# A change to a kernel

A Trainium2 kernel in Tile. Each change is traced through the code before it is run; then its result is given, and at the end why.

## The inputs

From the reference program:

~~~python
D_MODEL = 1024
BATCH = 1
SEQ = 2048
DEPTH = 1
D_MIX = D_MODEL
GLA_HEADS = 4
GLA_VW = D_MIX // 2
GLA_KW = GLA_VW // 2
GLA_DV = GLA_VW // GLA_HEADS
GLA_DK = GLA_KW // GLA_HEADS
GLA_GATE_RANK = 16
GLA_GATE_NORM = 16.0
GLA_CHUNK = 64
RWKV_VW = D_MIX - GLA_VW
RWKV_HEAD = 64
RWKV_HEADS = RWKV_VW // RWKV_HEAD
DECAY_LORA = 64
AAA_LORA = 64
GATE_LORA = 128
MV_LORA = 32
GN_EPS = 64e-5
D_FF = 128 * ((8 * D_MODEL // 3 + 127) // 128)
CONV_W = 3
NORM_EPS = 1e-6
N_MOD = 6
GLA_COLS = 2 * GLA_KW + 2 * GLA_VW + GLA_GATE_RANK
RWKV_COLS = 3 * RWKV_VW + DECAY_LORA + AAA_LORA + GATE_LORA
IN_COLS = GLA_COLS + RWKV_COLS
kernel_name = 'hybrid_gla_rwkv7_convffn_adaln'
_first_inputs = setup_inputs
_narrow_inputs = setup_inputs
~~~

The reference program's inputs, by name, type and shape:

~~~text
x: float32 [1, 2048, 1024]
c: float32 [1, 1024]
ada_w: float32 [1, 1024, 6144]
ada_b: float32 [1, 6144]
norm_mix_g: float32 [1, 1024]
w_in: float32 [1, 1024, 3344]
w_in_vres: float32 [0, 1024, 32]
gla_gk_up: float32 [1, 16, 256]
gla_gk_b: float32 [1, 256]
gla_norm_g: float32 [1, 128]
rwkv_mu: float32 [1, 1792]
rwkv_mu_vres: float32 [0, 32]
w_lora_up: float32 [1, 64, 512]
w0: float32 [1, 512]
a_lora_up: float32 [1, 64, 512]
a0: float32 [1, 512]
g_lora_up: float32 [1, 128, 512]
v_lora_up: float32 [0, 32, 512]
v0: float32 [0, 512]
k_k: float32 [1, 512]
k_a: float32 [1, 512]
r_k: float32 [1, 8, 64]
gn_g: float32 [1, 512]
gn_b: float32 [1, 512]
w_out: float32 [1, 1024, 1024]
norm_ffn_g: float32 [1, 1024]
ffn_up: float32 [1, 1024, 5632]
ffn_conv_w: float32 [1, 3, 5632]
ffn_conv_b: float32 [1, 5632]
ffn_down: float32 [1, 2816, 1024]
final_g: float32 [1024]
~~~

## The kernel

This version passes the check below. Parts that the changes do not touch are left out, as marked.

~~~python
from contextlib import ExitStack
import numpy as np
import concourse.bass as bass
import concourse.tile as tile
from concourse import mybir
from concourse._compat import with_exitstack
F32 = mybir.dt.float32
F32R = mybir.dt.float32r
BF16 = mybir.dt.bfloat16
U32 = mybir.dt.uint32
AF = mybir.ActivationFunctionType
ALU = mybir.AluOpType
P = 128
D = 1024
KT = 8
NB = 512
CQ = 128
NC_ = 2
NH = 22
DFF = 2816
EPS = 1e-6
GN_EPS = 64e-5
DECAY = float(np.exp(-0.5))
TQ, TK, TV, TG, TZ, TR, TRK, TRV, TWA, TPG = 0, 2, 4, 8, 12, 13, 17, 21, 25, 26
NPROJ = 27
_CL = {}
# ... lines 27 to 31 left out
NCST = _off
def constants():
    c = np.zeros((P, NCST), np.float32)
    def put(name, a):
        o, w = _CL[name]
        a = np.asarray(a, np.float32).reshape(a.shape[0], -1)
        assert a.shape[1] == w
        c[:a.shape[0], o:o + w] = a
    i = np.arange(P)
    j64 = np.arange(64)
    same = (i[:, None] // 64) == (i[None, :] // 64)
    put("ident", np.eye(P))
    put("m64", np.broadcast_to(np.arange(256) % 64 > 0, (P, 256)))
    put("bones", same)
    put("cen", np.eye(P) - same / 64.0)
    put("strict", (i[:, None] % 64) < j64[None, :])
    put("incl", (i[:, None] % 64) <= j64[None, :])
    put("half", np.stack([(i % 32) < 16, (i % 32) >= 16], 1))
    put("inv", ((i % 32) < 16)[:, None] & (np.arange(32)[None, :] >= 16))
    ind = np.zeros((P, 4, 8))
    for j in range(4):
        ind[:64, j, 2 * j] = 1
        ind[64:, j, 2 * j + 1] = 1
    put("ind", ind)
    jj = (i % 64)[:, None]
    ii = j64[None, :]
    ms = [((jj // (2 * s)) == (ii // (2 * s))) & (jj % (2 * s) < s) & (ii % (2 * s) >= s) for s in (32, 16, 8, 4, 2, 1)]
    ms.append(jj == ii)
    put("glam", np.stack(ms, 1))
    t = i[:, None]
    p = i[None, :]
    w = [t > p]
    for s in (64, 32, 16, 8, 4, 2, 1):
        ref = (p // (2 * s)) * 2 * s + s - 1
        left = p % (2 * s) < s
        w.append(np.where(left, (t > p) & (t <= ref), (t > ref) & (t <= p)))
    w.append(t <= p)
    put("wlev", np.stack(w, 1))
    return c
_VL = {}
_off = 0
for _n, _w in (("ada_b", 48), ("norm_mix_g", 8), ("norm_ffn_g", 8), ("gla_norm_g", 1), ("mu", 14),
               ("w0", 4), ("a0", 4), ("k_k", 4), ("k_a", 4), ("r_k", 4), ("gn_g", 4), ("gn_b", 4),
               ("conv_w", 132), ("conv_b", 44), ("final_g", 8), ("zone", 1)):
    _VL[_n] = (_off, _w)
    _off += _w
NVEC = _off
@with_exitstack
def hybrid_kernel(ctx, tc, x, cst, vec, c_row, ada_t, w_in, w_first, w_z, gk_up, wa_up, g_up,
                  w_out, ffn_up, ffn_down, out, T=2048):
    nc = tc.nc
    NBLK = T // NB
    V = nc.vector
    A = nc.scalar
    G = nc.gpsimd
    PE = nc.tensor
    const = ctx.enter_context(tc.tile_pool(name="const", bufs=1))
    dram = ctx.enter_context(tc.tile_pool(name="dram", bufs=1, space=bass.MemoryType.DRAM))
    ph1 = ExitStack()
    psum_s = ctx.enter_context(tc.tile_pool(name="psum_s", bufs=2, space=bass.MemoryType.PSUM))
    pools = {"psum": ph1.enter_context(tc.tile_pool(name="psum1", bufs=2, space=bass.MemoryType.PSUM)), "g": 2}
    def transpose(out, in_):
        PE.transpose(out=out, in_=in_, identity=ident)
    def gbank():
        return pools["psum"].tile([P, 512], F32, name="g_bank", tag="g", bufs=pools["g"])
    def bank(tag):
        own = tag in ("rs", "rj")
        return (psum_s if own else pools["psum"]).tile([P, 512], F32, name=tag + "_bank", tag=tag, bufs=1 if own else 2)
    vt = const.tile([P, NVEC], F32, name="vt")
    nc.sync.dma_start(out=vt, in_=vec)
    def vcol(name, k=0, n=1):
        o, w = _VL[name]
        return vt[:, o + k:o + k + n]
    c0 = _CL["wlev"][0]
    ct = const.tile([P, c0], F32, name="ct")
    def cc(name):
        o, w = _CL[name]
        return ct[:, o:o + w]
    ident = cc("ident")
    mhalf = const.tile([P, 8], F32, name="mhalf")
    V.memset(mhalf, -0.5)
    proj = [[None] * NPROJ for _ in range(NBLK)]
    groups = ((TQ, 2), (TK, 2), (TV, 4), (TG, 4), (TZ, 1), (TR, 4), (TRK, 4), (TRV, 4), (TWA, 1), (TPG, 1))
    pd = [{t0: dram.tile([P, n, NB], F32, name=f"proj_{b}_{t0}") for t0, n in groups} for b in range(NBLK)]
    mixd = [dram.tile([P, 8, NB], F32, name=f"mix_{b}") for b in range(NBLK)]
    x2d = [dram.tile([P, KT, NB], F32, name=f"x2_{b}") for b in range(NBLK)]
    mod = const.tile([P, 48], F32, name="mod")
    rn2 = const.tile([P, NBLK, 4], F32, name="rn2")
    ones1 = const.tile([P, 1], F32, name="ones1")
    V.memset(ones1, 1.0)
    cl = ph1.enter_context(tc.tile_pool(name="cl", bufs=1))
    pools["w"] = ph1.enter_context(tc.tile_pool(name="wp1", bufs=2))
    pools["np"], pools["nst"], pools["nhl"], pools["nev"] = 2, 5, 3, 2
    pools["h"] = ph1.enter_context(tc.tile_pool(name="hp1", bufs=1))
    pools["hb"] = 9
    split_n = [0]
    class Weights:
        def __init__(self, src, split=True, cols=1024):
            n = pools["np"]
            step = 1024 // n
            self.step = step
            self.st, self.hi, self.lo = [], [], []
            for i in range((cols + step - 1) // step):
                w = min(step, cols - i * step)
                t = pools["w"].tile([P, step], F32, name="w_st", tag="wst", bufs=pools["nst"])
                nc.sync.dma_start(out=t[:, 0:w], in_=src[:, i * step:i * step + w])
                self.st.append(t)
                if split:
                    hi = pools["w"].tile([P, step], F32R, name="w_hi", tag="whi", bufs=pools["nhl"])
                    lo = pools["w"].tile([P, step], F32R, name="w_lo", tag="wlo", bufs=pools["nhl"])
                    A.copy(out=hi[:, 0:w], in_=t[:, 0:w])
                    split_n[0] += 1
                    eng = G if split_n[0] % 3 == 0 else V
                    eng.tensor_tensor(out=lo[:, 0:w], in0=t[:, 0:w], in1=hi[:, 0:w].bitcast(F32), op=ALU.subtract)
                    self.hi.append(hi)
                    self.lo.append(lo)
        def cut(self, which, a, n):
            i = a // self.step
            return which[i][:, a - i * self.step:a - i * self.step + n]
        def pair(self, a, n):
            return self.cut(self.hi, a, n), self.cut(self.lo, a, n)
    QB, VB, ON_POOL = 1, 1, (6, 7)
    acc2 = const.tile([P, 96], F32, name="ada_acc")
    def ada_dot(ft):
        ws = Weights(ada_t[ft], split=False).st
        for i in range(2):
            V.scalar_tensor_tensor(out=ws[i], in0=ws[i], scalar=0.5, in1=scr[:, i * NB:(i + 1) * NB], op0=ALU.mult, op1=ALU.mult,
                                   accum_out=acc2[:, i * 48 + ft:i * 48 + ft + 1])
    def ada_rest():
        for ft in range(16, 48):
            ada_dot(ft)
            yield
        V.tensor_tensor(out=mod[:, 16:48], in0=acc2[:, 16:48], in1=acc2[:, 64:96], op=ALU.add)
        V.tensor_tensor(out=mod[:, 16:48], in0=mod[:, 16:48], in1=vcol("ada_b", 16, 32), op=ALU.add)
        V.scalar_tensor_tensor(out=mod[:, 32:40], in0=mod[:, 32:40], scalar=1.0, in1=vcol("norm_ffn_g", 0, 8), op0=ALU.add, op1=ALU.mult)
    def sum_tok(sums):
        ps = gbank()
        for t in range(4):
            PE.matmul(out=ps[:, t:t + 1], lhsT=sums[:, t * P:(t + 1) * P], rhs=ones1, start=True, stop=True)
        return ps
    def rstd_tok(r, ps):
        V.tensor_scalar(out=r, in0=ps[:, 0:4], scalar1=1.0 / D, scalar2=EPS, op0=ALU.mult, op1=ALU.add)
        G.tensor_tensor(out=r, in0=r, in1=mhalf[:, 0:4], op=ALU.pow)
    def spread(np_, r):
        ps = gbank()
        for t in range(4):
            PE.matmul(out=ps[:, t * P:(t + 1) * P], lhsT=r[:, t:t + 1].broadcast_to([P, P]), rhs=ident, start=True, stop=True)
        rb = np_.tile([P, NB], F32, name="rbc", tag="ns", bufs=1)
        A.copy(out=rb, in_=ps)
        return rb
    def add_square(np_, acc, src, first, eng):
        if first:
            A.activation(out=acc, in_=src, func=AF.Square)
        else:
            sq = np_.tile([P, NB], F32, name="x_sq", tag="sq", bufs=1)
            A.activation(out=sq, in_=src, func=AF.Square)
            eng.tensor_tensor(out=acc, in0=acc, in1=sq, op=ALU.add)
    def modulate(np_, src, rb, at, ks, h):
        for k in ks:
            hi, lo = hpair()
            h.append((hi, lo))
            xk = np_.tile([P, NB], F32, name="x_k", tag="xt", bufs=2)
            nc.sync.dma_start(out=xk, in_=src(k))
            V.scalar_tensor_tensor(out=xk, in0=xk, scalar=mod[:, at + 8 + k:at + 9 + k], in1=rb, op0=ALU.mult, op1=ALU.mult)
            A.activation(out=hi, in_=xk, func=AF.Identity, bias=mod[:, at + k:at + k + 1])
            V.scalar_tensor_tensor(out=lo, in0=xk, scalar=mod[:, at + k:at + k + 1], in1=hi.bitcast(F32), op0=ALU.add, op1=ALU.subtract)
    def gemm3(ps, w, h):
        for k in range(KT):
            wh, wl = w.pair(k * P, P)
            hi, lo = h[k]
            PE.matmul(out=ps, lhsT=wh, rhs=hi, start=k == 0, stop=False)
            PE.matmul(out=ps, lhsT=wh, rhs=lo, start=False, stop=False)
            PE.matmul(out=ps, lhsT=wl, rhs=hi, start=False, stop=k == KT - 1)
    ap = ph1.enter_context(tc.tile_pool(name="ap", bufs=2))
    carry = const.tile([P, 14], F32, name="carry")
    G.memset(carry, 0.0)
    omu = const.tile([P, 14], F32, name="omu")
    V.tensor_scalar(out=omu, in0=vcol("mu", 0, 14), scalar1=-1.0, scalar2=1.0, op0=ALU.mult, op1=ALU.add)
    def dst_of(b, t):
        for t0, n in groups:
            if t0 <= t < t0 + n:
                return pd[b][t0][:, t - t0, :]
    def hpair():
        hi = pools["h"].tile([P, NB], F32R, name="h_hi", tag="hhi", bufs=pools["hb"])
        lo = pools["h"].tile([P, NB], F32R, name="h_lo", tag="hlo", bufs=pools["hb"])
        return hi, lo
    ahead = {}
    EXTRA = pools["hb"] - KT
    def stats_a(b):
        src = lambda k: x[k, :, b * NB:(b + 1) * NB]
        acc = ap.tile([P, NB], F32, name="x_ss", tag="ns", bufs=1)
        for k in range(KT):
            xk = ap.tile([P, NB], F32, name="x_k", tag="xt", bufs=2)
            nc.sync.dma_start(out=xk, in_=src(k))
            add_square(ap, acc, xk, k == 0, G)
        r = const.tile([P, 4], F32, name=f"rn1_{b}")
        rstd_tok(r, sum_tok(acc))
        return r
    def stage_a(b, ks):
        src = lambda k: x[k, :, b * NB:(b + 1) * NB]
        if ks[0] == 0:
            ahead[b] = (spread(ap, ahead[b]), [])
        modulate(ap, src, ahead[b][0], 0, ks, ahead[b][1])
    def evacuate(b, t, ps):
        ev = ap.tile([P, NB], F32, name="ev", tag="ev", bufs=pools["nev"])
        if t < TZ:
            A.activation(out=ev, in_=ps, func=AF.Copy, scale=0.125 if t < TK else 1.0)
        else:
            m = t - TR
            A.activation(out=ev, in_=ps, func=AF.Copy, scale=omu[:, m:m + 1])
            V.scalar_tensor_tensor(out=ev[:, 1:NB], in0=ps[:, 0:NB - 1], scalar=vcol("mu", m), in1=ev[:, 1:NB], op0=ALU.mult, op1=ALU.add)
            G.tensor_tensor(out=ev[:, 0:1], in0=ev[:, 0:1], in1=carry[:, m:m + 1], op=ALU.add)
            A.activation(out=carry[:, m:m + 1], in_=ps[:, NB - 1:NB], func=AF.Copy, scale=vcol("mu", m))
        nc.sync.dma_start(out=dst_of(b, t), in_=ev)
    def stage_b(b):
        h = ahead.pop(b)[1]
        order = [TZ] + [t for t in range(8 if b == 0 else 0, TZ)] + [TWA, TPG] + [TR + i for i in range(12)]
        for i_, t in enumerate(order):
            if b + 1 < NBLK:
                if i_ == len(order) - 15:
                    ahead[b + 1] = stats_a(b + 1)
                if i_ == len(order) - 7:
                    stage_a(b + 1, range(0, EXTRA))
                if i_ == len(order) - 1:
                    stage_a(b + 1, range(EXTRA, KT))
            if t == TZ:
                ps = gbank()
                w = Weights(w_z, split=False, cols=KT * 32)
                for i in range(2):
                    for p_ in range(2):
                        for j in range(4):
                            k = 4 * i + j
                            PE.matmul(out=ps[32 * j:32 * j + 32], lhsT=w.cut(w.st, k * 32, 32), rhs=h[k][p_].bitcast(F32),
                                      start=i == 0 and p_ == 0, stop=i == 1 and p_ == 1)
                ev = ap.tile([P, NB], F32, name="ev", tag="ev", bufs=pools["nev"])
                A.activation(out=ev, in_=ps, func=AF.Identity, bias=vcol("zone"))
                nc.sync.dma_start(out=pd[b][TZ][:, 0, :], in_=ev)
                yield
                continue
            ps = gbank()
            gemm3(ps, Weights(w_in[t if t < TZ else t - 1]), h)
            evacuate(b, t, ps)
            yield
    filler, lag = [None], [500]
    def fill(n=1):
        at = tc.cur_priority
        tc.cur_priority = at + lag[0]
        for _ in range(n):
            if filler[0] is not None and next(filler[0], "end") == "end":
                filler[0] = None
        tc.cur_priority = at
    def stage_d(b):
        h = []
        for k in range(KT):
            hi, lo = hpair()
            h.append((hi, lo))
            m = ap.tile([P, NB], F32, name="mx", tag="ev", bufs=pools["nev"])
            nc.sync.dma_start(out=m, in_=mixd[b][:, k, :])
            A.copy(out=hi, in_=m)
            V.tensor_tensor(out=lo, in0=m, in1=hi.bitcast(F32), op=ALU.subtract)
        acc = ap.tile([P, NB], F32, name="x_ss", tag="ns", bufs=1)
        for ft in range(KT):
            ps = gbank()
            gemm3(ps, Weights(w_out[ft]), h)
            xr = ap.tile([P, NB], F32, name="xr", tag="xt", bufs=2)
            nc.sync.dma_start(out=xr, in_=x[ft, :, b * NB:(b + 1) * NB])
            V.scalar_tensor_tensor(out=xr, in0=ps, scalar=mod[:, 16 + ft:17 + ft], in1=xr, op0=ALU.mult, op1=ALU.add)
            add_square(ap, acc, xr, ft == 0, G)
            nc.sync.dma_start(out=x2d[b][:, ft, :], in_=xr)
            yield
        rstd_tok(rn2[:, b], sum_tok(acc))
    cp = ph1.enter_context(tc.tile_pool(name="cp", bufs=1))
    cg = ph1.enter_context(tc.tile_pool(name="cg", bufs=1))
    late = ("rw_sv", "rw_uv", "rw_yq", "s_tmp", "hn_rkrj", "yf0", "yf1", "p1s", "g_up_sb", "rw_v", "rw_pg", "rw_bv", "rw_ec",
            "rw_rbk", "rw_t", "rw_bkt", "rw_mab", "rw_y16", "rw_x32", "rw_z32")
    def ctile(shape, dt, name, tag=None, bufs=1):
        tag = tag or name
        early = tag.startswith("gl_") or tag in ("wlev", "gk_up_sb", "qz", "atf", "atd0", "atd1", "sc_row")
        return (cl if tag in late else cg if early else cp).tile(shape, dt, name=name, tag=tag, bufs=bufs)
    def cst1(shape, name, src=None, dt=F32):
        t = ctile(shape, dt, name)
        if src is not None:
            nc.sync.dma_start(out=t, in_=src)
        return t
    slots = (("rw_bk", 1), ("rw_rbk", 2), ("rw_rbk", 2), ("gl_vg", VB))
    scr = ctile([P, D], F32, name="sc_row")
    nc.sync.dma_start(out=scr, in_=c_row.broadcast_to([P, D]))
    x0 = []
    for i in range(4):
        t_ = ctile([P, 2, NB], F32, name="x0", tag=slots[i][0], bufs=slots[i][1])
        nc.sync.dma_start(out=t_, in_=x[2 * i:2 * i + 2, :, 0:NB].rearrange("k p t -> p k t"))
        x0.append(t_)
    nc.sync.dma_start(out=ct, in_=cst[:, 0:c0])
    th = ctile([P, D], F32, name="sc_th", tag="gl_d", bufs=2)
    A.activation(out=th, in_=scr, func=AF.Tanh, scale=0.5)
    V.scalar_tensor_tensor(out=scr, in0=th, scalar=1.0, in1=scr, op0=ALU.add, op1=ALU.mult)
    ss = ap.tile([P, NB], F32, name="x_ss", tag="ns", bufs=1)
    for i in range(4):
        sq = ctile([P, 2, NB], F32, name="x0_sq", tag="rw_t", bufs=2)
        A.activation(out=sq, in_=x0[i], func=AF.Square)
        if i == 0:
            V.tensor_tensor(out=ss, in0=sq[:, 0], in1=sq[:, 1], op=ALU.add)
        else:
            for j in range(2):
                V.tensor_tensor(out=ss, in0=ss, in1=sq[:, j], op=ALU.add)
    r0 = const.tile([P, 4], F32, name="rn1_0")
    rstd_tok(r0, sum_tok(ss))
    rb = spread(ap, r0)
    b1 = const.tile([P, 8], F32, name="ada_b1")
    V.tensor_scalar(out=b1, in0=vcol("ada_b", 8, 8), scalar1=1.0, scalar2=None, op0=ALU.add)
    banks = [gbank(), gbank()] + [bank(t_) for t_ in ("gl", "gl", "rp", "rp", "rs", "rj")]
    h0 = []
    for k in range(KT):
        for ft in (8 + k, k):
            w = ctile([P, D], F32, name="ada_st", tag=("gl_d", "rw_t")[k % 2], bufs=2)
            nc.sync.dma_start(out=w, in_=ada_t[ft])
            V.scalar_tensor_tensor(out=w, in0=w, scalar=0.5, in1=scr, op0=ALU.mult, op1=ALU.mult, accum_out=acc2[:, ft:ft + 1])
        V.tensor_scalar(out=mod[:, 8 + k:9 + k], in0=acc2[:, 8 + k:9 + k], scalar1=b1[:, k:k + 1], scalar2=vcol("norm_mix_g", k), op0=ALU.add, op1=ALU.mult)
        V.tensor_tensor(out=mod[:, k:k + 1], in0=acc2[:, k:k + 1], in1=vcol("ada_b", k), op=ALU.add)
        xk = x0[k // 2][:, k % 2]
        G.tensor_tensor(out=xk, in0=xk, in1=rb, op=ALU.mult)
        hi, lo = hpair()
        A.activation(out=hi, in_=xk, func=AF.Identity, scale=mod[:, 8 + k:9 + k], bias=mod[:, k:k + 1])
        A.activation(out=xk, in_=xk, func=AF.Identity, scale=mod[:, 8 + k:9 + k], bias=mod[:, k:k + 1])
        V.tensor_tensor(out=lo, in0=xk, in1=hi.bitcast(F32), op=ALU.subtract)
        h0.append((hi, lo))
        w = Weights(w_first[k])
        for j in range(8):
            wh, wl = w.pair(j * P, P)
            PE.matmul(out=banks[j], lhsT=wh, rhs=hi, start=k == 0, stop=False)
            PE.matmul(out=banks[j], lhsT=wh, rhs=lo, start=False, stop=False)
            PE.matmul(out=banks[j], lhsT=wl, rhs=hi, start=False, stop=k == KT - 1)
    for i, t in enumerate((TQ, TK, TV, TV + 2)):
        t_ = ctile([P, 2, NB], F32, name="p0", tag=slots[i][0], bufs=slots[i][1])
        for j in range(2):
            A.activation(out=t_[:, j], in_=banks[2 * i + j], func=AF.Copy, scale=0.125 if t == TQ else 1.0)
        dst = pd[0][min(t, TV)]
        nc.sync.dma_start(out=dst[:, t - min(t, TV):t - min(t, TV) + 2], in_=t_)
    ahead[0] = (rb, h0)
    wa_up = cst1([P, 512], "wa_up", wa_up)
    g_up_sb = cst1([P, 512], "g_up_sb", g_up)
    gk_up_sb = cst1([P, 256], "gk_up_sb", gk_up)
    wlev = cst1([P, 1152], "wlev", dt=F32R)
    for i_ in range(3):
        wtmp = ap.tile([P, 384], F32, name="wtmp", tag="ev", bufs=pools["nev"])
        nc.sync.dma_start(out=wtmp, in_=cst[:, c0 + i_ * 384:c0 + (i_ + 1) * 384])
        A.copy(out=wlev[:, i_ * 384:(i_ + 1) * 384], in_=wtmp)
    w0h = cst1([P, 4], "w0h")
    V.tensor_scalar(out=w0h, in0=vcol("w0", 0, 4), scalar1=0.5, scalar2=None, op0=ALU.mult)
    a0h = cst1([P, 4], "a0h")
    V.tensor_scalar(out=a0h, in0=vcol("a0", 0, 4), scalar1=0.5, scalar2=None, op0=ALU.mult)
    kah = cst1([P, 8], "kah")
    V.tensor_scalar(out=kah[:, 0:4], in0=vcol("k_a", 0, 4), scalar1=0.5, scalar2=None, op0=ALU.mult)
    V.tensor_scalar(out=kah[:, 4:8], in0=vcol("k_a", 0, 4), scalar1=-0.5, scalar2=1.0, op0=ALU.mult, op1=ALU.add)
    gng_h = cst1([P, 1], "gng_h")
    V.tensor_scalar(out=gng_h, in0=vcol("gla_norm_g"), scalar1=0.5, scalar2=None, op0=ALU.mult)
    yfs = [cst1([P, NC_, 4, 64], f"yf{i}") for i in range(2)]
    p1s = cst1([P, 2, 4, 64], "p1s")
# ... lines 390 to 401 left out
    def gla(b, ch):
# ... lines 403 to 411 left out
        ps = bank("gl")
        PE.matmul(out=ps[:, 0:256], lhsT=z, rhs=gk_up_sb, start=True, stop=True)
        ga = ctile([P, 256], F32, name="gl_ga", tag="gl_ga")
        A.activation(out=ga, in_=ps[:, 0:256], func=AF.Abs)
        A.activation(out=ga, in_=ga, func=AF.Exp, scale=-1.0)
        A.activation(out=ga, in_=ga, func=AF.Ln, bias=1.0)
        V.scalar_tensor_tensor(out=ga, in0=ps[:, 0:256], scalar=0.0, in1=ga, op0=ALU.min, op1=ALU.subtract)
        gh = ctile([P, 2, 256], F32R, name="gl_gh", tag="gl_gh")
        A.copy(out=gh[:, 0], in_=ga)
        V.tensor_tensor(out=gh[:, 1], in0=ga, in1=gh[:, 0].bitcast(F32), op=ALU.subtract)
# ... lines 422 to 426 left out
        A.copy(out=vtk, in_=vps.rearrange("p (h d) -> p h d", h=4))
# ... lines 428 to 500 left out
        G.tensor_scalar(out=rn, in0=rn, scalar1=1.0 / 128.0, scalar2=EPS, op0=ALU.mult, op1=ALU.add)
        G.tensor_tensor(out=rn, in0=rn, in1=mhalf[:, 0:4], op=ALU.pow)
        V.tensor_tensor(out=osb, in0=opv, in1=rn.unsqueeze(2).broadcast_to([P, 4, P]), op=ALU.mult)
# ... lines 504 to 507 left out
        A.activation(out=osq, in_=vg[:, 1], func=AF.Tanh, scale=0.5)
        V.scalar_tensor_tensor(out=osq, in0=osq, scalar=1.0, in1=vg[:, 1], op0=ALU.add, op1=ALU.mult)
        V.scalar_tensor_tensor(out=osq, in0=xpv, scalar=gng_h[:, 0:1], in1=osq, op0=ALU.mult, op1=ALU.mult)
        nc.sync.dma_start(out=mixd[b][:, 0:4, cs], in_=osq)
    def qp(name, tag=None):
        return ctile([P, 4, CQ], F32, name=name, tag=tag or name, bufs=1)
    def head_norm(sq, tag, pre):
        ps = bank(tag)
# ... lines 516 to 519 left out
        G.tensor_tensor(out=rk, in0=rk, in1=mhalf, op=ALU.pow)
        rx = ctile([P, 8, 64], F32, name="hn_rx", tag="rw_e" if tag == "rp" else "s_tmp", bufs=1)
        A.copy(out=rx, in_=rk.unsqueeze(2).broadcast_to([P, 8, 64]))
# ... lines 523 to 528 left out
    def rwkv_p(b, q, n):
        cs = slice(q * CQ, (q + 1) * CQ)
        K, R = qp("rw_k"), qp("rw_r")
        VV = ctile([P, 4, CQ], F32, name="rw_v", tag="rw_v", bufs=2)
# ... lines 533 to 540 left out
        A.activation(out=wa[0:64], in_=wa[0:64], func=AF.Tanh)
# ... lines 542 to 549 left out
        G.tensor_scalar(out=lw, in0=lw, scalar1=-0.5 * DECAY, scalar2=-0.5 * DECAY, op0=ALU.mult, op1=ALU.add)
# ... lines 551 to 553 left out
        G.tensor_scalar(out=an, in0=an, scalar1=-0.5, scalar2=-0.5, op0=ALU.mult, op1=ALU.add)
# ... lines 555 to 567 left out
        A.activation(out=e65[:, :, :, 1:65], in_=lw.rearrange("p j (c t) -> p j c t", t=64), func=AF.Exp)
        A.activation(out=lw, in_=lw, func=AF.Exp, scale=-1.0)
        eiv = lw.rearrange("p j (c t) -> p j c t", t=64)
        V.tensor_copy(out=ec, in_=e65[:, :, :, 64])
        V.tensor_tensor(out=kp_, in0=kp_, in1=K, op=ALU.mult)
        G.tensor_tensor(out=an, in0=an, in1=kk, op=ALU.mult)
# ... lines 574 to 577 left out
        T_ = ctile([P, NC_, 4, 3, 64], F32, name="rw_t", tag="rw_t", bufs=2)
# ... lines 579 to 581 left out
        V.tensor_tensor(out=tv[:, 2], in0=rc, in1=e65[:, :, :, 1:65], op=ALU.mult)
# ... lines 583 to 604 left out
        md = dram.tile([2, 8, 4 * 1040], F32, name="inv_a", tag="inv_a", bufs=2)
# ... lines 606 to 616 left out
        ps = bank("rp")
# ... lines 618 to 620 left out
        V.tensor_tensor(out=bv, in0=pv, in1=VV, op=ALU.mult)
# ... lines 622 to 631 left out
    def rwkv_i(p):
# ... lines 633 to 640 left out
        yld = dram.tile([2, 8, 4, 16, 16], F32, name="inv_y", tag="inv_y", bufs=2)
# ... lines 642 to 653 left out
        V.transpose(out=flat(x32), in_=flat(z32))
        ps = bank("rj")
        pv = ps.rearrange("p (a t) -> p a t", t=32)
        for a_ in range(8):
# ... lines 658 to 661 left out
        A.copy(out=qm, in_=pv[:, 0:8])
        ps = bank("rj")
        pv = ps.rearrange("p (a t) -> p a t", t=32)
        for a_ in range(8):
# ... lines 666 to 668 left out
        V.copy_predicated(out=z32, mask=inv_m, data=pv[:, 0:8])
        V.transpose(out=flat(x32), in_=flat(z32))
# ... lines 671 to 676 left out
        ps = bank("rj")
        pv = ps.rearrange("p (a t) -> p a t", t=32)
        for a_ in range(8):
# ... lines 680 to 686 left out
        ps = bank("rj")
        pv = ps.rearrange("p (a t) -> p a t", t=32)
        for a_ in range(8):
# ... lines 690 to 696 left out
    def values(n, c):
        VV = parts[n]["VV"]
        if "sv" not in state:
            state["sv"] = ctile([P, 2, 4, 64], F32, name="rw_sv", tag="rw_sv", bufs=2)
            G.memset(state["sv"][0:64, 0], 0.0)
            G.memset(state["sv"][64:128, 1], 0.0)
        sv = state["sv"]
        uv = ctile([P, 2, 4, 64], F32, name="rw_uv", tag="rw_uv", bufs=2)
        ps = bank("rj")
        pv = ps.rearrange("p (h d) -> p h d", h=8)
        for h in range(4):
# ... lines 708 to 710 left out
        for t_ in (sv, uv):
            A.copy(out=t_[64:128, 0], in_=pv[64:128, 0:4])
            A.copy(out=t_[0:64, 1], in_=pv[0:64, 0:4])
        state["uv"] = uv
    def rwkv_s(n):
# ... lines 716 to 721 left out
        for c in range(NC_):
            sv, uv = state["sv"], state["uv"]
            ps = bank("rs")
            pv = ps.rearrange("p (h d) -> p h d", h=8)
            for h in range(4):
                for par in range(2):
                    PE.matmul(out=pv[par * 64:par * 64 + 64, h, :], lhsT=T_[:, c, h, par, :], rhs=sv[:, par, h, :], start=True, stop=True)
            for par in range(2):
                r = slice(par * 64, par * 64 + 64)
                A.copy(out=p1s[r, par], in_=pv[r, 0:4])
            ps = bank("rs")
            pv = ps.rearrange("p (h d) -> p h d", h=8)
            for h in range(4):
                for par in range(2):
                    PE.matmul(out=pv[par * 64:par * 64 + 64, h, :], lhsT=yf[:, c, h, :], rhs=p1s[:, par, h, :], start=True, stop=True)
            for par in range(2):
                r = slice(par * 64, par * 64 + 64)
                A.copy(out=uv[r, par], in_=pv[r, 0:4])
            fill()
            ps = bank("rs")
            pv = ps.rearrange("p (h d) -> p h d", h=8)
            for h in range(4):
# ... lines 744 to 750 left out
            state["sv"] = svn
            nn, nc_ = (n, 1) if c == 0 else (n + 1, 0)
            if nn < len(units):
                values(nn, nc_)
            ps = bank("rs")
            pv = ps.rearrange("p (h d) -> p h d", h=8)
            for h in range(4):
                for par in range(2):
                    r = slice(par * 64, par * 64 + 64)
                    PE.matmul(out=pv[r, h, :], lhsT=sv[r, par, h, :], rhs=T_[r, c, h, 2, :], start=h == 0, stop=False)
            for h in range(4):
                for par in range(2):
                    r = slice(par * 64, par * 64 + 64)
                    PE.matmul(out=pv[r, h, :], lhsT=uv[:, par, h, :], rhs=rbk[:, c, par, h, :], start=False, stop=h == 3)
            A.copy(out=yq[:, :, c * 64:(c + 1) * 64], in_=pv[:, 0:4])
        if n % 4 != 3:
            rwkv_j(parts[n + 1], n + 1)
        ysq = ctile([P, 4, CQ], F32, name="rw_ysq", tag="s_tmp", bufs=1)
        A.activation(out=ysq, in_=yq, func=AF.Square)
        nx = head_norm(ysq, "rj", lambda o, i: V.tensor_scalar(out=o, in0=i, scalar1=1.0 / 64.0, scalar2=GN_EPS, op0=ALU.mult, op1=ALU.add))
        for j in range(4):
            V.scalar_tensor_tensor(out=yq[:, j], in0=yq[:, j], scalar=vcol("gn_g", j), in1=nx[:, j], op0=ALU.mult, op1=ALU.mult)
            V.scalar_tensor_tensor(out=yq[:, j], in0=yq[:, j], scalar=vcol("gn_b", j), in1=bv[:, j], op0=ALU.add, op1=ALU.add)
        A.activation(out=pg, in_=pg, func=AF.Tanh, scale=0.5)
        G.tensor_scalar(out=pg, in0=pg, scalar1=0.5, scalar2=0.5, op0=ALU.mult, op1=ALU.add)
        ps = bank("rj")
        pv = ps.rearrange("p (j t) -> p j t", j=4)
        for j in range(4):
            PE.matmul(out=pv[:, j, :], lhsT=g_up_sb[:, j * P:(j + 1) * P], rhs=pg, start=True, stop=True)
        V.tensor_tensor(out=yq, in0=pv, in1=yq, op=ALU.mult)
        nc.sync.dma_start(out=mixd[b][:, 4:8, cs], in_=yq)
        if n % 4 == 3 and n + 1 < len(units):
            rwkv_j(parts[n + 1], n + 1)
    filler[0] = stage_b(0)
    fill(100)
    rest = ada_rest()
    units = [(b, q) for b in range(NBLK) for q in range(4)]
    nu = len(units)
    parts = {}
    def spare():
        for b in range(NBLK - 1):
            yield from stage_d(b)
    def boundary(n):
        if n % 4 == 0:
            if n > 0:
                fill(100)
            nb = n // 4 + 1
            if nb == NBLK:
                lag[0] = 2000
            filler[0] = stage_b(nb) if nb < NBLK else spare()
    def prepare(n):
        parts[n] = rwkv_p(*units[n], n)
        rwkv_i(parts[n])
        for _ in range(ADA_N):
            next(rest, None)
    ADA_N = 3
    boundary(0)
    prepare(0)
    rwkv_j(parts[0], 0)
    prepare(1)
    gla(*units[0])
    gla(*units[1])
    for n in range(nu):
        if n + 2 < nu:
            boundary(n + 2)
        rwkv_s(n)
        parts.pop(n)
        if n + 2 < nu:
            prepare(n + 2)
# ... lines 820 to 823 left out
    HB = 2
    pools["psum"] = ctx.enter_context(tc.tile_pool(name="psum2", bufs=6, space=bass.MemoryType.PSUM, reuse_waits="tile"))
    pools["g"] = 6
    lp = ctx.enter_context(tc.tile_pool(name="lp", bufs=1, reuse_waits="tile"))
    ep = ctx.enter_context(tc.tile_pool(name="ep", bufs=2, reuse_waits="tile"))
    pools["w"] = ctx.enter_context(tc.tile_pool(name="wp2", bufs=2, reuse_waits="tile"))
    pools["np"], pools["nst"], pools["nhl"], pools["nev"] = 1, 2, 3, 2
    hps = [ctx.enter_context(tc.tile_pool(name=f"hp2{i}", bufs=8, reuse_waits="tile")) for i in range(2)]
    pools["hb"] = 8
    ap = ctx.enter_context(tc.tile_pool(name="np2", bufs=2, reuse_waits="tile"))
    ccar = lp.tile([P, 2 * NH, 2], F32, name="ccar", bufs=1)
    G.memset(ccar, 0.0)
    o_cw, _ = _VL["conv_w"]
    def conv_tile(t, hs):
        w = Weights(ffn_up[t])
        cvs = []
        for h in hs:
            ps = gbank()
            gemm3(ps, w, h)
            ub = ep.tile([P, NB + 2], F32, name="ub", tag="ub")
            G.tensor_copy(out=ub[:, 0:2], in_=ccar[:, t])
            A.copy(out=ub[:, 2:NB + 2], in_=ps)
            cv = ep.tile([P, NB], F32, name="cv", tag="cv", bufs=4)
            A.activation(out=cv, in_=ps, func=AF.Identity, scale=vt[:, o_cw + 88 + t:o_cw + 89 + t], bias=vcol("conv_b", t))
            V.scalar_tensor_tensor(out=cv, in0=ub[:, 1:NB + 1], scalar=vt[:, o_cw + 44 + t:o_cw + 45 + t], in1=cv, op0=ALU.mult, op1=ALU.add)
            V.scalar_tensor_tensor(out=cv, in0=ub[:, 0:NB], scalar=vt[:, o_cw + t:o_cw + t + 1], in1=cv, op0=ALU.mult, op1=ALU.add)
            G.tensor_copy(out=ccar[:, t], in_=ub[:, NB:NB + 2])
            cvs.append(cv)
        return cvs
    def stage_h(b):
        h = []
        pools["h"] = hps[1 - b % 2]
        modulate(ap, lambda k: x2d[b][:, k, :], spread(ap, rn2[:, b]), 24, range(KT), h)
        return h
    kgroups = ((0, 5), (5, 10), (10, 14), (14, 18), (18, 22))
    def stage_e(e, hs):
        bs_ = range(e * HB, (e + 1) * HB)
        acc = [[lp.tile([P, NB], F32, name="acc", tag="acc", bufs=8 * HB) for _ in range(KT)] for _ in bs_]
        sums = [lp.tile([P, NB], F32, name="x_ss", tag="fs", bufs=HB) for _ in bs_]
        nxt = []
        for k0, k1 in kgroups:
            hid = []
            for j in range(k0, k1):
                cgs = conv_tile(j, hs)
                cvs = conv_tile(NH + j, hs)
                hid.append([])
                for cg, cv in zip(cgs, cvs):
                    th = ep.tile([P, NB], F32, name="th", tag="th")
                    A.activation(out=th, in_=cg, func=AF.Tanh, scale=0.5)
                    V.scalar_tensor_tensor(out=th, in0=th, scalar=1.0, in1=cg, op0=ALU.add, op1=ALU.mult)
                    V.scalar_tensor_tensor(out=th, in0=th, scalar=0.5, in1=cv, op0=ALU.mult, op1=ALU.mult)
                    pl, sfx, nb_ = (ep, "a", 3 * HB) if j - k0 < 3 else (lp, "b", 2 * HB)
                    hh = pl.tile([P, NB], F32R, name="hh", tag="hh" + sfx, bufs=nb_)
                    hl = pl.tile([P, NB], F32R, name="hl", tag="hl" + sfx, bufs=nb_)
                    A.copy(out=hh, in_=th)
                    V.tensor_tensor(out=hl, in0=th, in1=hh.bitcast(F32), op=ALU.subtract)
                    hid[-1].append((hh, hl))
            n = k1 - k0
            last = k1 == NH
            if last and (e + 1) * HB < NBLK:
                pools["h"] = hps[0]
                for _ in stage_d(NBLK - 1):
                    pass
                nxt = [stage_h(b) for b in range((e + 1) * HB, (e + 2) * HB)]
            for ft in range(KT):
                w = Weights(ffn_down[ft][:, k0 * P:k1 * P], cols=n * P)
                for i, b in enumerate(bs_):
                    ps = gbank()
                    for j in range(n):
                        wh, wl = w.pair(j * P, P)
                        hh, hl = hid[j][i]
                        PE.matmul(out=ps, lhsT=wh, rhs=hh, start=j == 0, stop=False)
                        PE.matmul(out=ps, lhsT=wh, rhs=hl, start=False, stop=False)
                        PE.matmul(out=ps, lhsT=wl, rhs=hh, start=False, stop=j == n - 1)
                    a_ = acc[i][ft]
                    if k0 == 0:
                        nc.sync.dma_start(out=a_, in_=x2d[b][:, ft, :])
                    V.scalar_tensor_tensor(out=a_, in0=ps, scalar=mod[:, 40 + ft:41 + ft], in1=a_, op0=ALU.mult, op1=ALU.add)
                    if last:
                        add_square(ap, sums[i], a_, ft == 0, V)
        for i, b in enumerate(bs_):
            r = ep.tile([P, 4], F32, name="rn3", tag="rn3", bufs=2)
            rstd_tok(r, sum_tok(sums[i]))
            rb = spread(ap, r)
            for ft in range(KT):
                a_ = acc[i][ft]
                V.scalar_tensor_tensor(out=a_, in0=a_, scalar=vcol("final_g", ft), in1=rb, op0=ALU.mult, op1=ALU.mult)
                nc.sync.dma_start(out=out[ft, :, b * NB:(b + 1) * NB], in_=a_)
        return nxt
    hs = [stage_h(b) for b in range(HB)]
    for e in range(NBLK // HB):
        hs = stage_e(e, hs)
def layout(inputs):
    f = lambda n: np.asarray(inputs[n])
    ca = np.ascontiguousarray
    def fm(v):
        return np.asarray(v).reshape(-1, P).T
    def col_tiles(w):
        k, n = w.shape
        return ca(w.reshape(k // P, P, n // P, P).transpose(2, 1, 0, 3).reshape(n // P, P, k))
    ada_w, ada_b = f("ada_w")[0], f("ada_b")[0]
    w_in = f("w_in")[0]
    cw = f("ffn_conv_w")[0]
    mu = f("rwkv_mu")[0]
    vec = np.zeros((P, NVEC), np.float32)
    def put(n, a):
        o, w = _VL[n]
        assert a.shape == (P, w), (n, a.shape)
        vec[:, o:o + w] = a
    put("ada_b", fm(ada_b))
    put("norm_mix_g", fm(f("norm_mix_g")[0]))
    put("norm_ffn_g", fm(f("norm_ffn_g")[0]))
    put("gla_norm_g", fm(f("gla_norm_g")[0]))
    put("mu", fm(mu))
    for n in ("w0", "a0", "k_k", "k_a", "gn_g", "gn_b"):
        put(n, fm(f(n)[0]))
    put("r_k", fm(f("r_k")[0].reshape(-1)))
    put("conv_w", np.concatenate([fm(cw[j]) for j in range(3)], 1))
    put("conv_b", fm(f("ffn_conv_b")[0]))
    put("final_g", fm(f("final_g")))
    put("zone", (np.arange(P) == 16)[:, None])
    wz = np.zeros((KT, P, 32), np.float32)
    wz[:, :, 0:16] = w_in[:, 1536:1552].reshape(KT, P, 16)
    gk = np.zeros((4, 32, 256), np.float32)
    gk[:, 0:16] = f("gla_gk_up")[0]
    gk[0, 16] = f("gla_gk_b")[0]
    return {
        "x": ca(f("x")[0].T.reshape(KT, P, -1)),
        "cst": constants(),
        "vec": vec,
        "c_row": ca(f("c")[0:1]),
        "ada_t": ca(ada_w.T.reshape(48, P, D)),
        "w_in": col_tiles(np.concatenate([w_in[:, 0:1536], w_in[:, 1552:]], 1)),
        "w_first": ca(w_in[:, 0:D].reshape(KT, P, D)),
        "w_z": ca(wz.transpose(1, 0, 2).reshape(P, KT * 32)),
        "gk_up": gk.reshape(P, 256),
        "wa_up": np.concatenate([f("w_lora_up")[0], f("a_lora_up")[0]], 0),
        "g_up": ca(f("g_lora_up")[0]),
        "w_out": col_tiles(f("w_out")[0]),
        "ffn_up": col_tiles(f("ffn_up")[0]),
        "ffn_down": col_tiles(f("ffn_down")[0]),
    }
def kernel(**inputs):
    import concourse.bacc as bacc
    from concourse.bass_utils import run_bass_kernel_spmd
    nc = bacc.Bacc("TRN2", target_bir_lowering=False, num_devices=1)
    arrays = layout(inputs)
    args = {n: nc.dram_tensor("in_" + n, a.shape, mybir.dt.from_np(a.dtype), kind="ExternalInput").ap() for n, a in arrays.items()}
    out = nc.dram_tensor("out_0", (KT, P, 2048), F32, kind="ExternalOutput").ap()
    with tile.TileContext(nc, schedule_with_timeline_sim=True) as tc:
        hybrid_kernel(tc, out=out, **args)
    r = run_bass_kernel_spmd(nc, [{"in_" + n: a for n, a in arrays.items()}], core_ids=[0])
    return np.ascontiguousarray(r.results[0]["out_0"].reshape(D, 2048).T).reshape(1, 2048, D)
~~~

## The check

Each version is built for the chip and then run in the instruction-level simulator with its race detector on. The run must end, and the outputs must be finite and agree with the reference within bounds. A version can fail by a data race, a semaphore race, a deadlock, NaN or inf, wrong values, a read of memory that it has not written, or a refusal by the build. The simulator fills memory that was never written with NaN and refuses most reads of bytes that still belong to an earlier tile. Tile gives a tile its slot at its first write; tiles of one tag take their slots in the order in which the code first writes them, while other ready work may be reordered; a deadlock over slots is found when the kernel is built. The race detector takes semaphore waits and drains, with what follows from them, as order. Queue order serves between TensorE's matmuls and transposes, except in the row-tile case below; on another engine it does not order a compute instruction's write after an earlier compute instruction's read, whatever the distance. It also counts as data races, when nothing orders them, two engines on one PSUM bank and 32-partition quadrant, reads included; two matmuls from different row tiles of one tiling mode into one bank and quadrant; and two Pool instructions in which different Q7 cores both read or both write the same 16 partitions, the cores being counted from each operand's start partition. A wait on an engine's compute instruction covers its earlier compute instructions. Most reads of SBUF or PSUM bytes last written under another tensor's name are refused, padding included.

## Change 1, to the kernel above

~~~diff
--- before.py
+++ after.py
@@ -94,6 +94,7 @@
         PE.transpose(out=out, in_=in_, identity=ident)
     def gbank():
         return pools["psum"].tile([P, 512], F32, name="g_bank", tag="g", bufs=pools["g"])
+    pools["norm"] = gbank
     def bank(tag):
         own = tag in ("rs", "rj")
         return (psum_s if own else pools["psum"]).tile([P, 512], F32, name=tag + "_bank", tag=tag, bufs=1 if own else 2)
@@ -165,7 +166,7 @@
         V.tensor_tensor(out=mod[:, 16:48], in0=mod[:, 16:48], in1=vcol("ada_b", 16, 32), op=ALU.add)
         V.scalar_tensor_tensor(out=mod[:, 32:40], in0=mod[:, 32:40], scalar=1.0, in1=vcol("norm_ffn_g", 0, 8), op0=ALU.add, op1=ALU.mult)
     def sum_tok(sums):
-        ps = gbank()
+        ps = pools["norm"]()
         for t in range(4):
             PE.matmul(out=ps[:, t:t + 1], lhsT=sums[:, t * P:(t + 1) * P], rhs=ones1, start=True, stop=True)
         return ps
@@ -173,7 +174,7 @@
         V.tensor_scalar(out=r, in0=ps[:, 0:4], scalar1=1.0 / D, scalar2=EPS, op0=ALU.mult, op1=ALU.add)
         G.tensor_tensor(out=r, in0=r, in1=mhalf[:, 0:4], op=ALU.pow)
     def spread(np_, r):
-        ps = gbank()
+        ps = pools["norm"]()
         for t in range(4):
             PE.matmul(out=ps[:, t * P:(t + 1) * P], lhsT=r[:, t:t + 1].broadcast_to([P, P]), rhs=ident, start=True, stop=True)
         rb = np_.tile([P, NB], F32, name="rbc", tag="ns", bufs=1)
@@ -272,7 +273,7 @@
             gemm3(ps, Weights(w_in[t if t < TZ else t - 1]), h)
             evacuate(b, t, ps)
             yield
-    filler, lag = [None], [500]
+    filler, lag = [None], [1000]
     def fill(n=1):
         at = tc.cur_priority
         tc.cur_priority = at + lag[0]
@@ -280,7 +281,7 @@
             if filler[0] is not None and next(filler[0], "end") == "end":
                 filler[0] = None
         tc.cur_priority = at
-    def stage_d(b):
+    def stage_d(b, acc=None):
         h = []
         for k in range(KT):
             hi, lo = hpair()
@@ -289,7 +290,8 @@
             nc.sync.dma_start(out=m, in_=mixd[b][:, k, :])
             A.copy(out=hi, in_=m)
             V.tensor_tensor(out=lo, in0=m, in1=hi.bitcast(F32), op=ALU.subtract)
-        acc = ap.tile([P, NB], F32, name="x_ss", tag="ns", bufs=1)
+        if acc is None:
+            acc = ap.tile([P, NB], F32, name="x_ss", tag="ns", bufs=1)
         for ft in range(KT):
             ps = gbank()
             gemm3(ps, Weights(w_out[ft]), h)
@@ -796,7 +798,7 @@
                 fill(100)
             nb = n // 4 + 1
             if nb == NBLK:
-                lag[0] = 2000
+                lag[0] = 1000
             filler[0] = stage_b(nb) if nb < NBLK else spare()
     def prepare(n):
         parts[n] = rwkv_p(*units[n], n)
@@ -856,61 +858,95 @@
         modulate(ap, lambda k: x2d[b][:, k, :], spread(ap, rn2[:, b]), 24, range(KT), h)
         return h
     kgroups = ((0, 5), (5, 10), (10, 14), (14, 18), (18, 22))
+    def hidden(j, hs, idx):
+        cgs = conv_tile(j, hs)
+        cvs = conv_tile(NH + j, hs)
+        out_ = []
+        for cg, cv in zip(cgs, cvs):
+            th = ep.tile([P, NB], F32, name="th", tag="th")
+            A.activation(out=th, in_=cg, func=AF.Tanh, scale=0.5)
+            V.scalar_tensor_tensor(out=th, in0=th, scalar=1.0, in1=cg, op0=ALU.add, op1=ALU.mult)
+            V.scalar_tensor_tensor(out=th, in0=th, scalar=0.5, in1=cv, op0=ALU.mult, op1=ALU.mult)
+            pl, sfx, nb_ = (ep, "a", 3 * HB) if idx < 3 else (lp, "b", 2 * HB)
+            hh = pl.tile([P, NB], F32R, name="hh", tag="hh" + sfx, bufs=nb_)
+            hl = pl.tile([P, NB], F32R, name="hl", tag="hl" + sfx, bufs=nb_)
+            A.copy(out=hh, in_=th)
+            V.tensor_tensor(out=hl, in0=th, in1=hh.bitcast(F32), op=ALU.subtract)
+            out_.append((hh, hl))
+        return out_
+    def down(ft, w, n, hid, i, a_, first, b):
+        ps = gbank()
+        for j in range(n):
+            wh, wl = w.pair(j * P, P)
+            hh, hl = hid[j][i]
+            PE.matmul(out=ps, lhsT=wh, rhs=hh, start=j == 0, stop=False)
+            PE.matmul(out=ps, lhsT=wh, rhs=hl, start=False, stop=False)
+            PE.matmul(out=ps, lhsT=wl, rhs=hh, start=False, stop=j == n - 1)
+        if first:
+            nc.sync.dma_start(out=a_, in_=x2d[b][:, ft, :])
+        V.scalar_tensor_tensor(out=a_, in0=ps, scalar=mod[:, 40 + ft:41 + ft], in1=a_, op0=ALU.mult, op1=ALU.add)
+    def finish(b, acc, sums):
+        r = lp.tile([P, 4], F32, name="rn3", tag="rn3", bufs=2)
+        rstd_tok(r, sum_tok(sums))
+        rb = spread(ap, r)
+        for ft in range(KT):
+            a_ = acc[ft]
+            if ft % 3 == 2:
+                G.tensor_tensor(out=a_, in0=a_, in1=rb, op=ALU.mult)
+                A.activation(out=a_, in_=a_, func=AF.Copy, scale=vcol("final_g", ft))
+            else:
+                V.scalar_tensor_tensor(out=a_, in0=a_, scalar=vcol("final_g", ft), in1=rb, op0=ALU.mult, op1=ALU.mult)
+            nc.sync.dma_start(out=out[ft, :, b * NB:(b + 1) * NB], in_=a_)
+    kgroups = ((0, 5), (5, 10), (10, 14), (14, 18), (18, 22))
+    pending = []
     def stage_e(e, hs):
         bs_ = range(e * HB, (e + 1) * HB)
-        acc = [[lp.tile([P, NB], F32, name="acc", tag="acc", bufs=8 * HB) for _ in range(KT)] for _ in bs_]
-        sums = [lp.tile([P, NB], F32, name="x_ss", tag="fs", bufs=HB) for _ in bs_]
+        acc = sums = None
         nxt = []
         for k0, k1 in kgroups:
             hid = []
             for j in range(k0, k1):
-                cgs = conv_tile(j, hs)
-                cvs = conv_tile(NH + j, hs)
-                hid.append([])
-                for cg, cv in zip(cgs, cvs):
-                    th = ep.tile([P, NB], F32, name="th", tag="th")
-                    A.activation(out=th, in_=cg, func=AF.Tanh, scale=0.5)
-                    V.scalar_tensor_tensor(out=th, in0=th, scalar=1.0, in1=cg, op0=ALU.add, op1=ALU.mult)
-                    V.scalar_tensor_tensor(out=th, in0=th, scalar=0.5, in1=cv, op0=ALU.mult, op1=ALU.mult)
-                    pl, sfx, nb_ = (ep, "a", 3 * HB) if j - k0 < 3 else (lp, "b", 2 * HB)
-                    hh = pl.tile([P, NB], F32R, name="hh", tag="hh" + sfx, bufs=nb_)
-                    hl = pl.tile([P, NB], F32R, name="hl", tag="hl" + sfx, bufs=nb_)
-                    A.copy(out=hh, in_=th)
-                    V.tensor_tensor(out=hl, in0=th, in1=hh.bitcast(F32), op=ALU.subtract)
-                    hid[-1].append((hh, hl))
+                hid.append(hidden(j, hs, j - k0))
+                while pending:
+                    finish(*pending.pop(0))
+            if acc is None:
+                acc = [[lp.tile([P, NB], F32, name="acc", tag="acc", bufs=8 * HB) for _ in range(KT)] for _ in bs_]
+                sums = [lp.tile([P, NB], F32, name="x_ss", tag="fs", bufs=HB) for _ in bs_]
             n = k1 - k0
             last = k1 == NH
-            if last and (e + 1) * HB < NBLK:
+            more = last and (e + 1) * HB < NBLK
+            if more:
                 pools["h"] = hps[0]
-                for _ in stage_d(NBLK - 1):
-                    pass
-                nxt = [stage_h(b) for b in range((e + 1) * HB, (e + 2) * HB)]
+                d3 = stage_d(NBLK - 1, lp.tile([P, NB], F32, name="d_ss", tag="hhb", bufs=2 * HB))
+                for _ in range(KT):
+                    next(d3)
+                h2 = stage_h((e + 1) * HB)
+            def weights(ft):
+                return Weights(ffn_down[ft][:, k0 * P:k1 * P], cols=n * P)
+            def one(ft, w, i):
+                down(ft, w, n, hid, i, acc[i][ft], k0 == 0, bs_[i])
+                if last:
+                    add_square(ap, sums[i], acc[i][ft], ft == 0, V)
+            if last and not more:
+                for i in range(HB):
+                    for ft in range(KT):
+                        one(ft, weights(ft), i)
+                    finish(bs_[i], acc[i], sums[i])
+                continue
             for ft in range(KT):
-                w = Weights(ffn_down[ft][:, k0 * P:k1 * P], cols=n * P)
-                for i, b in enumerate(bs_):
-                    ps = gbank()
-                    for j in range(n):
-                        wh, wl = w.pair(j * P, P)
-                        hh, hl = hid[j][i]
-                        PE.matmul(out=ps, lhsT=wh, rhs=hh, start=j == 0, stop=False)
-                        PE.matmul(out=ps, lhsT=wh, rhs=hl, start=False, stop=False)
-                        PE.matmul(out=ps, lhsT=wl, rhs=hh, start=False, stop=j == n - 1)
-                    a_ = acc[i][ft]
-                    if k0 == 0:
-                        nc.sync.dma_start(out=a_, in_=x2d[b][:, ft, :])
-                    V.scalar_tensor_tensor(out=a_, in0=ps, scalar=mod[:, 40 + ft:41 + ft], in1=a_, op0=ALU.mult, op1=ALU.add)
-                    if last:
-                        add_square(ap, sums[i], a_, ft == 0, V)
-        for i, b in enumerate(bs_):
-            r = ep.tile([P, 4], F32, name="rn3", tag="rn3", bufs=2)
-            rstd_tok(r, sum_tok(sums[i]))
-            rb = spread(ap, r)
-            for ft in range(KT):
-                a_ = acc[i][ft]
-                V.scalar_tensor_tensor(out=a_, in0=a_, scalar=vcol("final_g", ft), in1=rb, op0=ALU.mult, op1=ALU.mult)
-                nc.sync.dma_start(out=out[ft, :, b * NB:(b + 1) * NB], in_=a_)
+                w = weights(ft)
+                for i in range(HB):
+                    one(ft, w, i)
+                if more and ft == 1:
+                    for _ in d3:
+                        pass
+                if more and ft == 2:
+                    nxt = [h2, stage_h((e + 1) * HB + 1)]
+        if more:
+            pending.extend((b, acc[i], sums[i]) for i, b in enumerate(bs_))
         return nxt
     hs = [stage_h(b) for b in range(HB)]
+    pools["norm"] = lambda: bank("rj")
     for e in range(NBLK // HB):
         hs = stage_e(e, hs)
 def layout(inputs):
~~~

### Trace

1. The hunks in order:
   - `pools["norm"] = gbank` is a new indirection. `sum_tok` and `spread` take their PSUM tile through it.
   - `lag` becomes 1000 at both places (500 and 2000 before).
   - `stage_d` gains an optional `acc`.
   - The body of `stage_e` is split into `hidden`, `down` and `finish`. `rn3` moves from `ep` to `lp`.
   - `finish` puts every third `ft` on Pool and ScalarE.
   - `stage_e` defers `finish` through `pending`, and creates `acc` and `sums` after the first group's hidden tiles.
   - `d_ss` takes a slot of tag `hhb`. `stage_d(3)` is driven in two parts, and `stage_h(2)` and `stage_h(3)` are separated.
   - The last group of the last pair runs block by block.
   - `pools["norm"]` becomes `bank("rj")` after the first `stage_h` calls.

2. PSUM.
   - `psum_s` stays open through `ctx`, with tags `rs` and `rj` at one buffer each, so 2 banks. `psum2` holds tag `g` with 6. The sum is 8 banks of 2 KiB, unchanged.
   - In phase 1 `pools["norm"]()` calls `gbank`, which looks up `pools["psum"]` at call time, so the tile is the same as before.
   - After the switch, `sum_tok` opens an `rj` tile, writes columns 0 to 3 and returns it. `rstd_tok` reads `ps[:, 0:4]`, exactly the columns written. Only then does `spread` open the next `rj` tile and write columns 0 to 511 in four matmuls before `A.copy(out=rb, in_=ps)`.
   - Does any call hold two `rj` tiles at once? In `finish` the order is `sum_tok`, `rstd_tok`, `spread`, so one at a time. In `stage_h` there is only `spread`. One slot is enough.

3. The accumulation flags in `rj`. `sum_tok` uses `start=True` for four separate columns of one bank. The Trainium skill's PSUM page says such a start clears the bits of the whole bank but not the data. Each column has a single matmul, so nothing accumulates and the values stay. The last printed phase-1 user of `rj` is read by VectorE before its slot can be released. `rwkv_j` is left out.

4. `lag`. `fill` only sets `tc.cur_priority`. Could another priority lead to a slot cycle? First writes within a tag keep code order whatever the priority, and no phase-1 tile or instruction is added. The dependencies and the order of first writes in phase 1 remain those of the version above, which passes. The value alters timing only.

5. The generator split in `stage_e(0)`, last group (18, 22), `n` = 4, `more` true.
   - `for _ in range(KT): next(d3)` makes eight calls. The first builds all eight `hpair`s and `ft` 0; the eighth stops at the `yield` of `ft` 7. No `StopIteration` occurs.
   - `for _ in d3: pass`, at `ft == 1`, executes `rstd_tok(rn2[:, b], sum_tok(acc))` with `b` = 3.
   - `stage_h(3)` is called at `ft == 2`, so `rn2[:, 3]` is written before its `spread` reads it.
   - `stage_h(2)` reads `rn2[:, 2]` and `x2d[2]`, produced by `spare()`, whose range is blocks 0 to 2. The drain of that filler lies in the left-out lines 820 to 823; the old `stage_e` called `stage_h(2)` at the same point.

6. The h slots, eight pairs per pool.
   - Block 0 sits in `hps[1]`, block 1 in `hps[0]`. All `conv_tile` calls of e=0 are finished in code before `d3` starts, so their last readers precede.
   - `d3` takes `hps[0]`, 8 of 8. Its pairs are all obtained before `stage_h(2)` switches `pools["h"]` to `hps[1]`, which then takes 8 of 8.
   - `stage_h(3)` takes `hps[0]` again; the last readers of `d3`'s pairs are the eight `gemm3` calls, already emitted.
   - No tile waits on a later reader.

7. `d_ss` in `hhb`, 4 slots.
   - Group (14, 18) wrote two tiles of `hhb` (idx 3), and its `down` loop is over. Group (18, 22) wrote two and they are still held. `d_ss` is the third live tile.
   - Its first write is the Square of `ft` 0 over the whole [128, 512], so no stale or NaN byte is read. F32 and F32R elements both fill 2048 bytes per partition.
   - Its last reader is `sum_tok` at `ft == 1`, before e=1 needs four `hhb` slots at idx 3 and 4. It serves as an F32 `lhsT` with F32 `ones1`, as the earlier `x_ss` did.

8. Tag `ns`, one slot in the new `ap`. With `d_ss` moved away, it holds only `rbc` tiles: `stage_h(2)`, `stage_h(3)`, `finish(0)`, `finish(1)`, and the two finishes of e=1. Would leaving `stage_d`'s sum there have blocked? That would put `x_ss` live across `stage_h(2)`; the argument `acc` avoids exactly this, since `if acc is None` skips the `ns` tile.

9. The deferred `finish`.
   - `pending` receives (0, acc[0], sums[0]) and (1, ...). In e=1, after `hidden(0, ...)`, the `while` empties it. The 16 `acc` slots of e=0 are read out by DMA there.
   - New `acc` tiles are created later and first written by `nc.sync.dma_start(out=a_, in_=x2d[b][:, ft, :])` with `first` true. The 2 `fs` slots: the old sums are read in `finish`, the new ones are written in the last group.
   - `rn3` has two slots, and each `finish` uses one tile. Its move from `ep` to `lp` keeps the same size and count, so space does not grow.

10. Weights. `w = weights(ft)` is held over both `one` calls; the `stage_d` remainder and `stage_h` take no weights. `cols` = 512 or 640, below the step of 1024, so one piece. The final branch reloads per block: 16 loads, one pair live each. The closures use the current `k0`, `n`, `hid` and `last`, and are called inside the same trip.

11. The new instructions in `finish`.
    - `G.tensor_tensor` on `a_` and `rb`: both in SBUF, starting at partition 0, legal for Pool. The output equals an input element for element.
    - `A.activation(func=AF.Copy, scale=vcol(...))` with a pointer scale is the form `evacuate` uses with `omu`.
    - The product is a·rb·g, the same as the VectorE form up to rounding. Pool to ScalarE to DMA is a chain on one tile, which Tile guards by semaphores.

12. The end of e=1. `last and not more` runs block 2 with `ft` 0 to 7 then `finish`, and block 3 likewise. `continue` ends the final trip, `more` is False, `nxt` is empty and nothing reads it. `pending` is empty, so all four blocks reach `out` once.

13. Weighing. The second phase's slot counts close in code order, every new read has an earlier full write, and the arithmetic is unchanged. The riskiest access is `d_ss` in a tag shared with hidden tiles; it closes because only two `hhb` tiles are live in a four-slot tag and `for _ in d3` comes before the next pair. Some risk remains in left-out lines. The forecast is a pass.

Verdict before the run: it passes the check (chance of passing: 88 in 100).

### Result

The version passed the check.

## Why change 1 passed

A near version deadlocked:

~~~text
DeadlockException: Deadlock detected!
Tile acc_24093 (needed by I-24133, InstDMACopy from kernel.py::885) is waiting for a slot of tag 'acc' (without tag= or offset=, a tile's tag is its name) of pool 'lp' (bufs=16); all of that tag's slots are held by acc_18489, acc_18490, acc_18491, acc_18492, acc_18493, acc_18494, acc_18495, acc_18496, acc_18497, acc_18498, acc_18499, acc_18500, acc_18501, acc_18502, acc_18503, acc_18504.
Tile rbc_22783 (needed by I-22784, InstTensorCopy from kernel.py::181) is waiting for a slot of tag 'ns' of pool 'np2' (bufs=1); all of that tag's slots are held by x_ss_22475.
[cut]
~~~

From that version to this one:

~~~diff
--- before.py
+++ after.py
@@ -282,5 +282,5 @@
                 filler[0] = None
         tc.cur_priority = at
-    def stage_d(b):
+    def stage_d(b, acc=None):
         h = []
         for k in range(KT):
@@ -291,5 +291,6 @@
             A.copy(out=hi, in_=m)
             V.tensor_tensor(out=lo, in0=m, in1=hi.bitcast(F32), op=ALU.subtract)
-        acc = ap.tile([P, NB], F32, name="x_ss", tag="ns", bufs=1)
+        if acc is None:
+            acc = ap.tile([P, NB], F32, name="x_ss", tag="ns", bufs=1)
         for ft in range(KT):
             ps = gbank()
@@ -917,5 +918,5 @@
             if more:
                 pools["h"] = hps[0]
-                d3 = stage_d(NBLK - 1)
+                d3 = stage_d(NBLK - 1, lp.tile([P, NB], F32, name="d_ss", tag="hhb", bufs=2 * HB))
                 for _ in range(KT):
                     next(d3)
~~~

The weakest place is the split `stage_d(3)`. Its running sum is first written by the Square at `ft` 0, but its last reader, `sum_tok(acc)`, is emitted only at `ft == 1` of the down loop, after `h2 = stage_h((e + 1) * HB)`. In between, `spread` writes `rbc` in tag `ns` of `np2`, which has one slot.

The near version put the sum in that slot. The message says so: `rbc_22783` waits for `ns`, held by `x_ss_22475`. The code supplies a likely rest of the cycle, in the cut part: `spread`'s PSUM tile holds the only `rj` bank until `A.copy(out=rb, in_=ps)` runs, and `sum_tok`, which would free `x_ss`, needs that bank next. The wait on `acc_24093` is likely a consequence, since the first pair's 16 `acc` tiles are released by the deferred `finish`, which needs `ns` and `rj`.

Here `lp.tile([P, NB], F32, name="d_ss", tag="hhb", bufs=2 * HB)` is passed in and `if acc is None` skips `ns`. `hhb` has four slots, of which the last group holds two, and nothing writes `hhb` again until the second pair's first group, after `for _ in d3` has read the sum.

The deciding rule, from the check's text and the message: a tile takes its slot at first write, and first writes of a tag keep code order.

On a chip. No chip run of this version is shown, and a pass in the simulator leaves that open.

The trace in hindsight. The forecast was right. Step 8 decided it: it asked whether the sum in `ns` would block across `stage_h(2)` and named `if acc is None` as the line that avoids it; step 7 showed that `hhb` has room. Neither linked the one-bank `rj` tag, which likely closes the near version's cycle. Step 8's list, "it holds only `rbc` tiles: `stage_h(2)`, `stage_h(3)`, `finish(0)`, `finish(1)`, and the two finishes of e=1", names six; the printed calls make eight, with `stage_h(0)` and `stage_h(1)`. Step 4's "`fill` only sets `tc.cur_priority`" is false as written: `fill` also advances the filler with `next`, though `lag` enters the priority alone, so its conclusion stands. Steps 3 and 5 touched left-out lines (`rwkv_j`, the drain before the second phase); the pass settles those doubts for the simulator only.

To carry over. When a generator is paused with a tile still to be read, check that no code run in the pause first writes the same one-slot tag while it holds the only bank that the reader needs.
